# A change to a kernel

A Trainium2 kernel in raw Bass. Each change is traced through the code before it is run; then its result is given, and at the end why.

## The inputs

From the reference program:

~~~python
D_MODEL = 1024
BATCH = 1
SEQ = 1024
DEPTH = 2
DEC_BATCH = 8
DEC_SEQ = 16
PAST_LEN = 512
CHUNK = 64
N_MIXERS = 2
N_A = (DEPTH + 1) // 2
N_B = DEPTH // 2
A_HEADS = 16
A_KV_HEADS = 4
A_HEAD_DIM = D_MODEL // A_HEADS
A_GROUP = A_HEADS // A_KV_HEADS
IDX_HEADS = 8
IDX_DIM = 64
TOPK_MAX = 256
Q_BLOCK = 128
A_SPLITS = [A_HEADS * A_HEAD_DIM, A_KV_HEADS * A_HEAD_DIM, A_KV_HEADS * A_HEAD_DIM,
            IDX_HEADS * IDX_DIM, IDX_DIM, IDX_HEADS]
A_IN = sum(A_SPLITS)
GLA_HEADS = 4
GLA_DK = D_MODEL // 2 // GLA_HEADS
GLA_DV = D_MODEL // GLA_HEADS
GLA_RANK = 16
GLA_TAU = 16.0
GLA_CHUNK = 64
B_SPLITS = [GLA_HEADS * GLA_DK, GLA_HEADS * GLA_DK, GLA_HEADS * GLA_DV, D_MODEL, GLA_RANK]
B_IN = sum(B_SPLITS)
D_FF = 4 * D_MODEL
EPS = 1e-6
kernel_name = 'dsa_gla_streaming_encoder_step'
_drawn_inputs = setup_inputs
def setup_inputs(seed: int = 0) -> dict:
    key = jax.random.key(seed)
    ks = jax.random.split(key, 20)
    f32 = jnp.float32
    nrm = lambda k, shp, s: jax.random.normal(k, shp, f32) * s
    return {
        'x_prompt': nrm(ks[0], (BATCH, SEQ, D_MODEL), 1.0),
        'x_sample': nrm(ks[1], (DEC_BATCH, DEC_SEQ, D_MODEL), 1.0),
        'cache_k': nrm(ks[2], (N_A, DEC_BATCH, PAST_LEN, A_KV_HEADS, A_HEAD_DIM), 1.0),
        'cache_v': nrm(ks[3], (N_A, DEC_BATCH, PAST_LEN, A_KV_HEADS, A_HEAD_DIM), 1.0),
        'cache_kidx': nrm(ks[4], (N_A, DEC_BATCH, PAST_LEN, IDX_DIM), 1.0),
        'state_gla': nrm(ks[5], (N_B, DEC_BATCH, GLA_HEADS, GLA_DK, GLA_DV), 1.0),
        'norm_mix': 1.0 + nrm(ks[6], (DEPTH, D_MODEL), 0.01),
        'norm_ffn': 1.0 + nrm(ks[7], (DEPTH, D_MODEL), 0.01),
        'norm_final': 1.0 + nrm(ks[8], (D_MODEL,), 0.01),
        'a_w_in': nrm(ks[9], (N_A, D_MODEL, A_IN), D_MODEL ** -0.5),
        'a_w_o': nrm(ks[10], (N_A, A_HEADS * A_HEAD_DIM, D_MODEL), (A_HEADS * A_HEAD_DIM) ** -0.5),
        'b_w_in': nrm(ks[11], (N_B, D_MODEL, B_IN), D_MODEL ** -0.5),
        'b_w_a2': nrm(ks[12], (N_B, GLA_RANK, GLA_HEADS * GLA_DK), GLA_RANK ** -0.5),
        'b_b_a': nrm(ks[13], (N_B, GLA_HEADS * GLA_DK), 0.1),
        'b_norm': 1.0 + nrm(ks[14], (N_B, GLA_DV), 0.01),
        'b_w_o': nrm(ks[15], (N_B, GLA_HEADS * GLA_DV, D_MODEL), (GLA_HEADS * GLA_DV) ** -0.5),
        'ffn_w_up': nrm(ks[16], (DEPTH, D_MODEL, D_FF), D_MODEL ** -0.5),
        'ffn_w_down': nrm(ks[17], (DEPTH, D_FF, D_MODEL), D_FF ** -0.5),
    }
def setup_inputs(seed=0):
    import zlib
    import numpy as np
    out = dict(_drawn_inputs(seed))
    spreads = {}
    factors = {}
    for name, (base, spread) in spreads.items():
        noise = np.random.default_rng([zlib.crc32(name.encode()), seed]).standard_normal(out[name].shape)
        drawn = base * np.exp(spread * noise) if base else spread * noise
        out[name] = __import__('jax').numpy.asarray(drawn.astype(out[name].dtype))
    for name, factor in factors.items():
        out[name] = (out[name] * factor).astype(out[name].dtype)
    return out
~~~

## The kernel

This version passes the check below. Parts that the changes do not touch are left out, as marked.

~~~python
from contextlib import ExitStack
import numpy as np
import concourse.bass as bass
from concourse import mybir
F32 = mybir.dt.float32
F32R = mybir.dt.float32r
U32 = mybir.dt.uint32
BF16 = mybir.dt.bfloat16
F16 = mybir.dt.float16
ACT = mybir.ActivationFunctionType
ALU = mybir.AluOpType
AX = mybir.AxisListType
P = 128
D = 1024
KB = D // P
SEQ, DEC_B, DEC_T, PAST = 1024, 8, 16, 512
NT_P = SEQ // P
NT = NT_P + 1
TOK = NT * P
# ... lines 20 to 27 left out
GH, DK, DV, RANK = 4, 128, 256, 16
TAU = 16.0
B_IN = 2 * GH * DK + GH * DV + D + RANK
# ... lines 31 to 40 left out
class Block:
# ... lines 42 to 51 left out
    def sb(self, name, shape, dt=F32):
        return self.ctx.enter_context(self.nc.sbuf_tensor(f"{self.name}_{name}", shape, dt))
    def ps(self, name, shape, dt=F32):
        return self.ctx.enter_context(self.nc.psum_tensor(f"{self.name}_{name}", shape, dt))
    def sem(self, name):
        self.sems.append(self.nc.alloc_semaphore(f"{self.name}_{name}"))
        return self.sems[-1]
# ... lines 59 to 63 left out
class Shared:
    def __init__(self, nc, ctx, name, ident, weights=True, raw0=None):
        def sb(what, shape, dt=F32):
            return ctx.enter_context(nc.sbuf_tensor(f"{name}_{what}", shape, dt))
        self.ident, self.sb = ident, sb
# ... lines 69 to 76 left out
        sb = self.sb
        self.raw = TwoSlots(self.raw0, sb("w_raw1", [P, KB, CW])) if first_raw else sb("w_raw", [P, 2, KB, CW])
        self.whi, self.wlo = sb("w_hi", [P, 2, KB, CW], F32R), sb("w_lo", [P, 2, KB, CW], F32R)
class TokenStage:
    XS = 4
    def __init__(self, b, sh, tag="", src_dram=None, src_sb=None, ready=None, gamma=None, y=None, order=None, banks=None, there=()):
# ... lines 83 to 95 left out
        if self.normed:
# ... lines 97 to 99 left out
            self.mhalf = b.sb(tag + "mhalf", [P, 1])
# ... lines 101 to 109 left out
    def cols(self, t):
        return slice(self.order[t] * P, (self.order[t] + 1) * P)
# ... lines 112 to 141 left out
    def pool_consts(self, e):
        if self.normed:
            e.memset(self.mhalf[:, :], -0.5).then_inc(self.mhalf_ready, 1)
            e.wait_ge(self.mhalf_ready, 1)
    def pool_rstd(self, e, t):
        if self.normed:
            e.wait_ge(self.sumsq_ready, t + 1)
            e.tensor_scalar(self.ms[:, t:t + 1], self.ss[:, t:t + 1], 1.0 / D, EPS, ALU.mult, ALU.add)\
                .then_inc(self.ms_ready, 1)
            e.wait_ge(self.ms_ready, t + 1)
            e.tensor_tensor(self.rstd[:, t:t + 1], self.ms[:, t:t + 1], self.mhalf[:, :], ALU.pow)\
                .then_inc(self.rstd_ready, 1)
    def dve_norm(self, e, t):
        if self.normed:
# ... lines 156 to 164 left out
            e.scalar_tensor_tensor(self.u[:, t % 2, :], self.tile(t), self.rstd[:, t:t + 1], self.g[:, :],
                                   ALU.mult, ALU.mult).then_inc(self.u_ready, 1)
# ... lines 167 to 196 left out
class Gemm:
    NB = 4
    def __init__(self, b, sh, chunks, preset, slot0=0, h=None, residual=None, next_w=None, acc_ring=4, loaded=False, orders=None):
# ... lines 200 to 219 left out
        orders = orders or {}
        for ci, c in enumerate(chunks):
            M = c["w"].shape[1]
            if c["form"] == "T":
                us = [dict(c=ci, g=g, j=j, m=min(P, M - j), n=GW) for g in orders.get(ci, range(NG)) for j in range(0, M, P)]
            else:
                us = [dict(c=ci, g=t // GRP, t=t, m=P, n=M) for t in orders.get(ci, range(NT))]
# ... lines 227 to 232 left out
        self.of = [[u for u in units if u["c"] == ci] for ci in range(len(chunks))]
# ... lines 234 to 248 left out
    def first_part(self, r):
        return (slice(None), self.slot(0), slice(KB // 2 * r, KB // 2 * (r + 1)), slice(0, self.width(0)))
# ... lines 251 to 355 left out
    def dve_evacuate(self, dve, u):
# ... lines 357 to 359 left out
        if u["op"] == "resid":
            cols = self.h[:, u["t"], u["c"] * CW:u["c"] * CW + n]
            if self.residual is not None:
                dve.wait_ge(self.res_in[s], 16 * (i // self.NB + 1))
                dve.tensor_tensor(cols, src, self.res[:, s, 0:n], ALU.add).then_inc(self.unit_out, 1)
            else:
                dve.tensor_tensor(cols, src, cols, ALU.add).then_inc(self.unit_out, 1)
        elif u["op"] == "silu":
            dve.wait_ge(self.sig_done, u["sig_before"] + 1)
            dve.tensor_tensor(self.stage[0:m, s, 0:n], src, self.sig[0:m, s, 0:n], ALU.mult).then_inc(self.unit_out, 1)
        elif u["op"] == "copy":
            dve.tensor_copy(self.stage[0:m, s, 0:n], src).then_inc(self.unit_out, 1)
        else:
            dve.tensor_scalar(self.stage[0:m, s, 0:n], src, u["op"], None, ALU.mult).then_inc(self.unit_out, 1)
# ... lines 374 to 505 left out
def mlp_phase(nc, name, sh, h, w_up, w_down, next_gamma, next_w=None, y=None):
# ... lines 507 to 510 left out
    with Block(nc, name) as b:
# ... lines 512 to 534 left out
        with nc.Block() as block:
# ... lines 536 to 637 left out
            def _(dve):
                def body(i, first, last):
                    for u in range(UU):
                        g, j = u // FB, u % FB
                        dve.wait_ge(relu_done, i * UU + (u + 1))
                        dve.tensor_tensor(sq[:, u % 2, :], relu[:, u % 2, :], relu[:, u % 2, :], ALU.mult)\
# ... lines 644 to 649 left out
                    for v in range(DU):
# ... lines 651 to 653 left out
                        dve.tensor_tensor(cols, dn_acc[:, v % 3, :], cols, ALU.add).then_inc(added, 1)
# ... lines 655 to 676 left out
class Choice:
# ... lines 678 to 684 left out
    def dve_round(self, dve, t):
# ... lines 686 to 692 left out
        self.done[t] = self.done.get(t, 0) + 1
        if self.done[t] == ROUNDS:
            dve.wait_ge(self.replaced, self.rounds)
            dve.tensor_scalar(sc, sc, CUT, NEG, ALU.is_gt, ALU.mult).then_inc(self.bias_done, 1)
# ... lines 697 to 743 left out
class Found:
# ... lines 745 to 747 left out
        self.sums, self.rank, self.mark = b.sb("found_sums", [P, SEQ]), b.sb("found_rank", [P, SEQ], F16), b.sb("found_mark", [P, SEQ], BF16)
# ... lines 749 to 756 left out
    def dve_part(self, dve, i, part):
# ... lines 758 to 760 left out
        sums, rank, mark, at = self.sums[:, 0:L], self.rank[:, 0:L], self.mark[:, 0:L], y.bitcast(F32)
        self.wait(dve)
        if part == 0:
            self.step(dve.tensor_scalar(sums, sc, at, BIG, ALU.is_le, ALU.mult))
            self.wait(dve)
            self.step(dve.tensor_tensor_reduce(sums, sums, sc, 1.0, BIG, ALU.add, ALU.min, self.above[:, 0:1]))
        elif part == 1:
            self.step(dve.tensor_scalar(mark, sc, at, None, ALU.is_gt, ALU.add, accum_out=self.count[:, 0:1]))
# ... lines 769 to 772 left out
        elif part == 2:
            self.step(dve.tensor_scalar(mark, sc, at, None, ALU.is_gt, ALU.add, accum_out=self.count[:, 0:1]))
            self.wait(dve)
            self.step(dve.tensor_scalar(self.need[:, :], self.count[:, :], -1.0, float(TOPK_P), ALU.mult, ALU.add))
            self.step(dve.tensor_scalar(mark, sc, at, None, ALU.is_equal))
        elif part == 3:
            self.step(dve.tensor_tensor_scan(rank, mark, mark, 0.0, ALU.add, ALU.max))
            self.wait(dve)
            self.step(dve.scalar_tensor_tensor(rank, rank, self.need[:, 0:1], mark, ALU.is_gt, ALU.mult))
        else:
            self.step(dve.scalar_tensor_tensor(sc, sc, at, rank, ALU.is_lt, ALU.max))
            self.wait(dve)
            dve.tensor_scalar(sc, sc, NEG, None, ALU.mult).then_inc(self.bias_done, 1)
def project_and_score_phase(nc, name, sh, chunks, slot0, qiT, wt, ki_out, score, cache_ki, ki_new, same_frame, s_bias, found,
# ... lines 787 to 792 left out
    with Block(nc, name) as b:
# ... lines 794 to 803 left out
        qi_s = b.sb("qi_s", [ID, DEC_B, IH, DEC_T])
        ws_raw, ws = b.sb("ws_raw", [P, DEC_B]), b.sb("ws", [P, DEC_B])
# ... lines 806 to 808 left out
        sums = b.ps("sums", [P, 2, 512])
# ... lines 810 to 825 left out
        for x in range(DEC_B):
            steps.append([("s_turn", x + 1, 0)][:x + 1 < DEC_B] + [("s_dots", x, 0)])
# ... lines 828 to 840 left out
        def add_sums():
            took = 0.0
            while to_add:
                plan.append(("s_add", to_add.pop(0)[0], 0))
                took += 1.0
                if plan[-1][1] == DEC_B - 1:
                    plan.append(("s_score", 0, 0))
            return took
        def unit():
# ... lines 850 to 852 left out
            if steps:
                plan.extend(steps[0])
                to_add.extend([x[1], 0] for x in steps[0] if x[0] == "s_dots")
                took += sum(PE_COST.get(x[0], 0.0) for x in steps.pop(0))
# ... lines 857 to 910 left out
        with nc.Block() as block:
            @block.sync
            def _(sp):
# ... lines 914 to 954 left out
                def load_early_q(v):
# ... lines 956 to 958 left out
                    sp.wait_ge(summed, DEC_B)
# ... lines 960 to 967 left out
                for kind, t, ih in plan:
                    if kind == "s_turn" and t + CR < DEC_B:
# ... lines 970 to 972 left out
                    elif kind == "unit":
# ... lines 974 to 976 left out
                        for load in early_after.get(t["i"], ()):
# ... lines 978 to 1003 left out
            def _(pe):
# ... lines 1005 to 1018 left out
                for kind, t, ih in plan:
                    if kind == "unit":
                        gm.pe_unit(pe, t)
                    elif kind == "index":
# ... lines 1023 to 1027 left out
                        for j in range(k):
                            cols = slice(j * L // k, (j + 1) * L // k)
                            for x, keys in enumerate((ki_hi, ki_lo)):
                                mm = pe.matmul(dst[:, j, 0:L // k], q_split[:, NUMBER[t] % 2, ih, :], keys[:, cols],
# ... lines 1032 to 1052 left out
                    elif kind == "s_add":
# ... lines 1054 to 1057 left out
                        pe.matmul(sums[:, 0, 0:PAST], sel[:, t * P:(t + 1) * P], rl[:, m % RR, 0:PAST],
                                  start=(t == 0), stop=(t == DEC_B - 1))
                        pe.matmul(sums[:, 1, 0:DEC_T], sel[:, t * P:(t + 1) * P], rl[:, m % RR, PAST:L_S],
                                  start=(t == 0), stop=(t == DEC_B - 1)).then_inc(summed, 1)
# ... lines 1062 to 1115 left out
            def _(dve):
                se.dve_begin(dve)
                dve.wait_ge(w_loaded, 16)
                dve.tensor_scalar(w[:, :, :], w_raw[:, :, :], IH ** -0.5, None, ALU.mult).then_inc(w_done, 1)
                for r in range(2):
                    dve.wait_ge(ki_hi_done, r + 1)
                    cols = slice(r * 512, (r + 1) * 512)
# ... lines 1123 to 1126 left out
                for kind, t, x in plan:
                    if kind == "s_new":
                        dve.wait_ge(ws_in, 16 * (IH + 1))
                        dve.tensor_scalar(ws[:, :], ws_raw[:, :], IH ** -0.5, None, ALU.mult).then_inc(ws_done, 1)
                        dve.wait_ge(ws_done, 1)
                        dve.wait_ge(sel_zero, 1)
                        dve.tensor_tensor(sel[:, :].rearrange("p (s n) -> p s n", s=DEC_B)[:, :, 0:DEC_T],
                                          ident_of[:, :].unsqueeze(1).broadcast_to([P, DEC_B, DEC_T]),
                                          ws[:, :].unsqueeze(2).broadcast_to([P, DEC_B, DEC_T]), ALU.mult).then_inc(sel_done, 1)
                    elif kind == "s_score":
                        dve.wait_ge(summed, DEC_B)
                        dve.tensor_copy(s_score[:, 0:L_S], sums[:, :, :].rearrange("p j n -> p (j n)")[:, 0:L_S])\
                            .then_inc(s_score_out, 1)
                    elif kind == "s_round":
# ... lines 1141 to 1148 left out
                        if t == S_ROUNDS - 1:
                            dve.wait_ge(s_replaced, S_ROUNDS)
                            dve.tensor_scalar(s_bias[:, :], s_score[:, 0:L_S], CUT, NEG, ALU.is_gt, ALU.mult).then_inc(s_bias_done, 1)
                    elif kind == "index":
# ... lines 1153 to 1155 left out
                        if x == 0:
                            dve.tensor_scalar(sc, rl[:, rn % RR, 0:L], w[:, t, 0:1], None, ALU.mult).then_inc(scored, 1)
                        else:
                            dve.wait_ge(scored, n)
                            dve.scalar_tensor_tensor(sc, rl[:, rn % RR, 0:L], w[:, t, x:x + 1], sc, ALU.mult, ALU.add)\
# ... lines 1161 to 1173 left out
def attention_phase(nc, name, ident, qT, k_out, v_out, score, cache_k, cache_v, k_new, v_new, s_bias, o, found, begun,
                    pre_k, pre_nk, pre_q, spare_w, spare_x, next_w):
    SAMPLE, ORDER = NT_P, ATT_ORDER
    PROMPT = [t for t in ORDER if t != SAMPLE]
    GH4 = HEADS // KVH
    PAIRS, PB, L_S = KVH // 2, PAST // P, PAST + DEC_T
    assert DEC_B * PAIRS == HEADS
# ... lines 1181 to 1186 left out
    stream = lambda n: ((n - start_of[SAMPLE]) // PAIRS, n % PAIRS)
# ... lines 1188 to 1218 left out
    left = [t for t in CHOICE if t not in SEARCHED for _ in range(ROUNDS - begun.get(t, 0))]
# ... lines 1220 to 1230 left out
    with Block(nc, name) as b:
# ... lines 1232 to 1238 left out
        q_s, q_new = b.sb("q_streams", [P, PAIRS, DEC_B, P]), pre_q[:, 0:PAIRS * GH4 * P].rearrange("p (a g n) -> p a g n", a=PAIRS, g=GH4)
# ... lines 1240 to 1246 left out
        nv, ckT = b.sb("new_v", [DEC_T, DEC_B, KVH * HD]), b.sb("cached_kT", [P, 2, PAST])
        open_, none = b.sb("open", [P, T0, T0 * P]), b.sb("none", [P, L_S // 2])
        rows_of = b.sb("rows_of", [P, DEC_B, P], BF16)
# ... lines 1250 to 1261 left out
        ck_in, cv_in = ([b.sem(f"{what}_in{i}") for i in range(SR)] for what in ("ck", "cv"))
        q_hi_done, q_lo_done = b.sem("q_hi_done"), b.sem("q_lo_done")
        qs_done, k_doubled, k_lo_done, new_v_in = b.sem("qs_done"), b.sem("k_doubled"), b.sem("k_lo_done"), b.sem("new_v_in")
# ... lines 1265 to 1270 left out
        with nc.Block() as block:
            @block.sync
            def _(sp):
# ... lines 1274 to 1321 left out
                for i, t in enumerate(ORDER):
# ... lines 1323 to 1330 left out
                    rows = o[SEQ:TOK, :].rearrange("(s t) (a c) -> a t s c", t=DEC_T, a=PAIRS)
                    for r in range(2):
                        for g in range(GH4):
                            p0, c0 = r * HD + g * DEC_T, (r * GH4 + g) * HD
                            tile = ot[p0:p0 + DEC_T, i % 2, :].rearrange("p (s a d) -> p s a d", a=PAIRS, d=HD)
                            for a in range(PAIRS):
                                sp.dma_start(rows[a][:, :, c0:c0 + HD], tile[:, :, a, :]).then_inc(o_stored[i % 2], 16)
# ... lines 1338 to 1361 left out
            def _(pe):
# ... lines 1363 to 1377 left out
                def turn_keys(n):
                    (s, pair), i = stream(n), key_bank[n]
# ... lines 1380 to 1386 left out
                def logits(n):
# ... lines 1388 to 1390 left out
                    if t == SAMPLE:
                        s, pair = stream(n)
                        pe.wait_ge(turned_out, key_bank[n] + 1)
                        if n == 0:
                            pe.wait_ge(qs_done, 2 * PAIRS)
# ... lines 1396 to 1403 left out
                    else:
# ... lines 1405 to 1409 left out
                        for j in range(k):
                            cols = slice(j * L // k, (j + 1) * L // k)
                            for y, keys in enumerate((k_hi, k_lo)):
                                mm = pe.matmul(slot[:, n % 2, j, 0:L // k], q_split[:, x % 2, hd, :],
                                               keys[:, hd // GH4, cols], start=(y == 0), stop=(y == 1))
# ... lines 1415 to 1423 left out
                def stream_values(n):
# ... lines 1425 to 1428 left out
                    s, pair = stream(n)
# ... lines 1430 to 1437 left out
                def values(q, half):
# ... lines 1439 to 1457 left out
                for n in range(-1, N + 8):
# ... lines 1459 to 1468 left out
                    if n in VALUES_AT:
                        values(*VALUES_AT[n])
# ... lines 1471 to 1473 left out
            def _(act):
# ... lines 1475 to 1483 left out
                for pair in range(PAIRS):
                    act.activation(q_s[0:HD, pair, :, 0:HD].rearrange("p b (g t) -> p g b t", t=DEC_T),
                                   q_new[0:HD, pair, :, :].rearrange("p g (b t) -> p g b t", t=DEC_T), ACT.Copy)\
                        .then_inc(qs_done, 1)
# ... lines 1488 to 1498 left out
                def turn_out(n):
                    for x, i in enumerate(bank_of[n]):
# ... lines 1501 to 1509 left out
                        rows = P if (c1 - c0) % P == 0 else c1 - c0
                        cols = max(c1 - c0, P)
                        act.activation(probs_T[0:rows, probs_slot(n), c0:c0 + cols], psT[0:rows, i % 2, 0:cols], ACT.Copy)\
# ... lines 1513 to 1542 left out
            def _(dve):
                def prompt_keys_lo(r):
                    i, cols = prep_bank[r], slice(r * P, (r + 1) * P)
# ... lines 1546 to 1548 left out
                def finish(g):
# ... lines 1550 to 1555 left out
                    if ORDER[i] == SAMPLE:
# ... lines 1557 to 1559 left out
                        for r in range(2):
                            half = slice(r * HD, (r + 1) * HD)
                            src = pv[half, g % 2, :].rearrange("p (h c) -> p h c", h=GH4)
                            dve.tensor_tensor(dst[half], src[:, :, half], by[half], ALU.mult).then_inc(o_done, 1)
                    else:
# ... lines 1565 to 1569 left out
                        dve.tensor_tensor(dst, pv[:, q % 2, 2 * P:4 * P].rearrange("p (x r d) -> p r x d", x=2, r=2), by, ALU.mult)\
                            .then_inc(o_done, 1)
                dve.tensor_copy(rows_of[:, :, :].rearrange("p s (x f) -> p s x f", f=DEC_T),
                                ident[:, :].rearrange("p (s f) -> p s f", f=DEC_T).unsqueeze(2)
                                .broadcast_to([P, DEC_B, P // DEC_T, DEC_T])).then_inc(rows_done, 1)
                dve.wait_ge(qs_zero, 1)
                for pair in range(PAIRS):
                    dve.tensor_copy(q_s[HD:P, pair, :, HD:P].rearrange("p b (g t) -> p g b t", t=DEC_T),
                                    q_new[HD:P, pair, :, :].rearrange("p g (b t) -> p g b t", t=DEC_T)).then_inc(qs_done, 1)
                for n in range(N + 8):
                    if n < N:
# ... lines 1581 to 1595 left out
                        dve.tensor_tensor_reduce(pieces(lg[:, n % LR, 0:L], L), pieces(slot[:, n % 2, :, :], L),
                                                 bias, -1.0, -FILL, ALU.add, ALU.min,
# ... lines 1598 to 1606 left out
def same_frame_table():
    m = np.zeros((2, P, DEC_B, P), np.float32)
    for s in range(DEC_B):
# ... lines 1610 to 1614 left out
def project_and_level_phase(nc, name, sh, chunks, slot0, qT, kT, aT, w_a2, b_a, masks, starts, ends, A_d, qe_d, kdT_d, v, early):
    HW = GH * P
    NL = len(LEVELS)
    XR = 3
    with Block(nc, name) as b:
# ... lines 1620 to 1628 left out
        qe, kd, kdT = b.sb("qe", [P, 2, HW]), b.sb("kd", [P, HW]), b.sb("kdT", [P, 2, HW])
# ... lines 1630 to 1652 left out
        def step(*what):
            plan.append(what)
# ... lines 1655 to 1657 left out
        def prepare(n, upto):
            if n < len(level_list):
                for what in ("dist", "decay", "operands")[:upto]:
                    step(what, n)
# ... lines 1662 to 1684 left out
        with nc.Block() as block:
            @block.sync
            def _(sp):
                def load(t):
                    i, cols = t % 2, slice(t * P, (t + 1) * P)
# ... lines 1690 to 1715 left out
                for kind, x, *_ in plan:
# ... lines 1717 to 1722 left out
                    elif kind == "store":
                        i, rows = x % 2, slice(x * P, (x + 1) * P)
                        sp.wait_ge(g_out, last_g[x] + 1)
                        sp.dma_start(A_d[rows, :], A[:, i, :]).then_inc(A_stored[i], 16)
                        sp.wait_ge(qe_done, x + 1)
                        sp.dma_start(qe_d[rows, :], qe[:, i, :]).then_inc(qe_stored[i], 16)
                        sp.wait_ge(kdT_done, x + 1)
                        sp.dma_start(kdT_d[rows, :], kdT[:, i, :]).then_inc(kdT_stored[i], 16)
# ... lines 1731 to 1738 left out
            def _(pool):
# ... lines 1740 to 1742 left out
                for kind, x, *_ in plan:
                    if kind == "operands":
# ... lines 1745 to 1754 left out
                        pool.tensor_tensor(xs[:, :, 0, :], ks[:, :, 0, :], ds[:, :, 0, :], ALU.mult).then_inc(x_done, 1)
                        pool.tensor_tensor(xs[:, :, 1, :], qs[:, :, 1, :], ds[:, :, 1, :], ALU.mult).then_inc(x_done, 1)
                    elif kind == "decayed":
# ... lines 1758 to 1761 left out
                        pool.tensor_tensor(qe[:, i, :], q[:, i, :, :].rearrange("p h n -> p (h n)"), e_b[:, :], ALU.mult)\
# ... lines 1763 to 1766 left out
                        pool.tensor_tensor(kd[:, :], k[:, i, :, :].rearrange("p h n -> p (h n)"), e_end[:, :], ALU.mult)\
# ... lines 1768 to 1771 left out
            def _(pe):
                for kind, t, *more in plan:
# ... lines 1774 to 1786 left out
                    elif kind == "product":
# ... lines 1788 to 1794 left out
                        for hd in range(GH):
                            cols = slice(hd * P, (hd + 1) * P)
# ... lines 1797 to 1802 left out
                    elif kind == "turn":
# ... lines 1804 to 1806 left out
                        for hd in range(GH):
                            cols = slice(hd * P, (hd + 1) * P)
# ... lines 1809 to 1811 left out
            def _(act):
                gm.act_w_hi(act, 1)
                for kind, t, *_ in plan:
# ... lines 1815 to 1837 left out
                    elif kind == "from_start":
# ... lines 1839 to 1843 left out
                        act.activation(ends[:, GH * t:GH * t + HW // w], bcum[:, t % 2, w - 1::w], ACT.Exp,
# ... lines 1845 to 1850 left out
                    elif kind == "turned":
# ... lines 1852 to 1854 left out
                        act.activation(kdT[:, t % 2, :], tp[:, :], ACT.Copy).then_inc(kdT_done, 1)
            @block.vector
            def _(dve):
                dve.wait_ge(const_in, 16 * 2)
                for kind, t, *more in plan:
                    if kind == "sums":
# ... lines 1861 to 1866 left out
                            dve.wait_ge(eb_done, t - 1)
                            dve.wait_ge(ends_done, t - 1)
                        dve.tensor_tensor_scan(bcum[:, t % 2, :], start[:, int(t == NT_P), :], la[:, :], 0.0, ALU.mult, ALU.add)\
                            .then_inc(b_done, 1)
                    elif kind == "dist":
                        n, (tt, i) = t, level_list[t]
                        w = LEVELS[i]
                        if i == levels_of(tt)[0]:
                            dve.wait_ge(b_done, tt + 1)
                        if n >= 2:
                            dve.wait_ge(dec_done, n - 1)
                        bs, ds = halves(bcum[:, tt % 2, :], w), halves(dist[:, n % 2, :], w)
                        ref = bs[:, :, 0, w - 1:w].broadcast_to([P, HW // (2 * w), w])
                        dve.tensor_tensor(ds[:, :, 0, :], ref, bs[:, :, 0, :], ALU.subtract).then_inc(dist_done, 1)
                        dve.tensor_tensor(ds[:, :, 1, :], bs[:, :, 1, :], ref, ALU.subtract).then_inc(dist_done, 1)
                    elif kind == "product":
                        i, m = more[0], g_no[t, more[0]]
                        dve.wait_ge(g_done, m + 1)
                        mk = mask[:, i, :].unsqueeze(1).broadcast_to([P, GH, P])
                        g, dst = (z.rearrange("p (h n) -> p h n", h=GH) for z in (G[:, m % 2, :], A[:, t % 2, :]))
                        if i == NL:
                            if t >= 2:
                                dve.wait_ge(A_stored[t % 2], 16 * (t // 2))
                            dve.tensor_tensor(dst, g, mk, ALU.mult).then_inc(g_out, 1)
                        else:
                            dve.wait_ge(g_out, m)
                            dve.copy_predicated(dst, mk.bitcast(U32), g).then_inc(g_out, 1)
                    elif kind == "to_end":
                        if t >= 1:
                            dve.wait_ge(eend_done, t)
                        w = P if t < NT_P else DEC_T
                        bs = bcum[:, t % 2, :].rearrange("p (n w) -> p n w", w=w)
                        ref = bs[:, :, w - 1:w].broadcast_to([P, HW // w, w])
                        dve.tensor_tensor(d_end[:, :].rearrange("p (n w) -> p n w", w=w), ref, bs, ALU.subtract)\
                            .then_inc(dend_done, 1)
# ... lines 1902 to 1908 stand in the diff
    gain_no, loads_att, loads_v, n_att, n_v = {}, [], [], [0] * R, [0] * R
# ... lines 1910 to 1923 stand in the diff
        kdT_s, v_s = b.sb("kdT_s", [P, HW]), b.sb("v_s", [P, D])
        S, S_in = b.sb("S", [P, 2, GH, DV]), b.sb("S_in", [P, DEC_B, GH, DV])
        qe_s, kd_s = b.sb("qe_s", [P, DEC_B, GH, 2 * DEC_T]), b.sb("kd_s", [P, 2, HW])
        junk, ss, ms, rstd = b.sb("junk", [P, DV]), b.sb("ss", [P, 2, GH]), b.sb("ms", [P, 2, GH]), b.sb("rstd", [P, 2, GH])
        og = b.sb("og", [P, 2, D])
        op, dS = b.ps("o", [P, 2, GH, DV]), b.ps("dS", [P, GH, DV])
        const_in, sin_in, sample_in = b.sem("const_in"), b.sem("sin_in"), b.sem("sample_in")
        att_in, v_in, g_in = ([b.sem(f"{what}_in{i}") for i in range(R)] for what in ("att", "v", "g"))
        mhalf_done, qs_zero = b.sem("mhalf_done"), b.sem("qs_zero")
        sig_done, silu_done, gate_done = b.sem("sig_done"), b.sem("silu_done"), b.sem("gate_done")
        dS_done, S_done, o_done = b.sem("dS_done"), b.sem("S_done"), b.sem("o_done")
        ss_done, ms_done, rstd_done, og_done = b.sem("ss_done"), b.sem("ms_done"), b.sem("rstd_done"), b.sem("og_done")
        qs_done, kds_done = b.sem("qs_done"), b.sem("kds_done")
# ... lines 1937 to 1942 stand in the diff
                def load(i):
                    t, x = ST_ORDER[i], i % R
                    rw = slice(t * P, (t + 1) * P)
                    if i >= R:
                        sp.wait_ge(o_done, i - R + 1)
                    if i > 0 and t < NT_P:
                        sp.dma_start(kdT[:, x, :], kdT_d[rw, :]).then_inc(att_in[x], 16)
                    for dst, src in ((A, A_d), (qe, qe_d)) if i > 0 else ():
                        sp.dma_start(dst[:, x, :], src[rw, :]).then_inc(att_in[x], 16)
                    if i > 0 and t < NT_P:
                        sp.dma_start(vt[:, x, :], v[rw, :]).then_inc(v_in[x], 16)
                    if i >= R:
                        sp.wait_ge(silu_done, i - R + 1)
                    sp.dma_start(gt[:, x, :], g[rw, :]).then_inc(g_in[x], 16)
                load(0)
                load(1)
                sp.dma_start(rows[:, :], stream_of).then_inc(const_in, 16)
                sp.dma_start(bn[:, :], bc(b_norm, DV)).then_inc(const_in, 16)
                load(2)
                sp.dma_start(kdT_s[:, :], kdT_d[SEQ:TOK, :]).then_inc(sample_in, 16)
                sp.dma_start(v_s[:, :], v[SEQ:TOK, :]).then_inc(sample_in, 16)
                for i in range(R, NT):
                    for s in SIN_BEFORE.get(i, ()):
                        sp.dma_start(S_in[:, s, :, :], state[s].rearrange("h p n -> p h n")).then_inc(sin_in, 16)
                    load(i)
                sp.dma_start(sh.raw0[:, :, :], next_w.rearrange("(k p) n -> p k n", p=P)).then_inc(next_in, 16)
                for t in range(NT_P):
# ... lines 1970 to 1978 stand in the diff
            def _(pool):
                pool.memset(mhalf[:, :], -0.5).then_inc(mhalf_done, 1)
                pool.wait_ge(mhalf_done, 1)
                def gates(i):
                    x = gate[:, i % 2, :]
                    pool.wait_ge(sig_done, i + 1)
                    pool.tensor_tensor(x, x, gt[:, i % R, :], ALU.mult).then_inc(silu_done, 1)
                    if i == 0:
                        pool.wait_ge(const_in, 32)
                    pool.wait_ge(silu_done, i + 1)
                    x = x.rearrange("p (h n) -> p h n", h=GH)
                    pool.tensor_tensor(x, x, bn[:, :].unsqueeze(1).broadcast_to([P, GH, DV]), ALU.mult)\
                        .then_inc(gate_done, 1)
                pool.memset(qe_s[:, :, :, :], 0.0).then_inc(qs_zero, 1)
                gates(0)
                for i in range(NT):
                    pool.wait_ge(ss_done, GH * (i + 1))
                    if i >= 2:
                        pool.wait_ge(og_done, GH * (i - 1))
                    pool.tensor_scalar(ms[:, i % 2, :], ss[:, i % 2, :], 1.0 / DV, EPS, ALU.mult, ALU.add).then_inc(ms_done, 1)
                    pool.wait_ge(ms_done, i + 1)
                    pool.tensor_tensor(rstd[:, i % 2, :], ms[:, i % 2, :], mhalf[:, :], ALU.pow).then_inc(rstd_done, 1)
                    if i + 1 < NT:
                        gates(i + 1)
                    if i == 3:
                        at = ST_PLACE[NT_P]
                        pool.wait_ge(qs_zero, 1)
                        pool.wait_ge(att_in[at % R], loads_att[at])
                        for s in range(DEC_B):
                            cols, to = slice(s * DEC_T, (s + 1) * DEC_T), slice(s % 2 * DEC_T, (s % 2 + 1) * DEC_T)
                            src = qe[:, at % R, :].rearrange("p (h n) -> p h n", h=GH)
# ... lines 2010 to 2017 stand in the diff
                        mm = pe.matmul(dS[:, hd, :], keys[:, hd * P:(hd + 1) * P], values[:, hd * DV:(hd + 1) * DV],
# ... lines 2019 to 2031 stand in the diff
                        pe.wait_ge(sample_in, 32)
                    if i >= 2:
                        pe.wait_ge(og_done, GH * (i - 1))
                        pe.wait_ge(ss_done, GH * (i - 1))
                    for hd in range(GH):
                        cols = slice(hd * P, (hd + 1) * P)
                        vs = (vt[:, i % R, :] if t < NT_P else v_s)[:, hd * DV:(hd + 1) * DV]
                        mm = pe.matmul(op[:, i % 2, hd, :], A[:, i % R, cols], vs, start=True, stop=(t == 0))
                        if 1 <= t < NT_P:
                            if hd == 0:
                                pe.wait_ge(S_done, GH * (gain_no["prompt", t - 1] + 1))
                            mm = pe.matmul(op[:, i % 2, hd, :], qe[:, i % R, cols], S[:, (t - 1) % 2, hd, :],
                                           start=False, stop=True)
                        if t == NT_P:
                            for x in range(2):
                                for j in range(DEC_B // 2):
                                    two = slice(2 * DEC_T * j, 2 * DEC_T * (j + 1))
# ... lines 2049 to 2057 stand in the diff
            @block.scalar
            def _(act):
                def sigmoid(i):
                    act.wait_ge(g_in[i % R], 16 * (i // R + 1))
                    if i >= 2:
                        act.wait_ge(og_done, GH * (i - 1))
                    act.activation(gate[:, i % 2, :], gt[:, i % R, :], ACT.Sigmoid).then_inc(sig_done, 1)
                sigmoid(0)
                for i in range(NT):
                    if i + 1 < NT:
                        sigmoid(i + 1)
                    act.wait_ge(o_done, i + 1)
                    if i >= 2:
                        act.wait_ge(ms_done, i - 1)
                    for hd in range(GH):
                        n = GH * i + hd
                        if n >= 1:
                            act.wait_ge(ss_done, n)
                        act.activation(junk[:, :], op[:, i % 2, hd, :], ACT.Square, accum_out=ss[:, i % 2, hd:hd + 1])\
                            .then_inc(ss_done, 1)
                    if i >= 1:
                        nxt.act_hi(act, i - 1)
                nxt.act_hi(act, NT - 1)
            @block.vector
            def _(dve):
                def states(t):
                    n = gain_no["prompt", t]
                    if t >= 2:
                        dve.wait_ge(o_done, ST_PLACE[t - 1] + 1)
                    for hd in range(GH):
                        if hd % 2 == 0:
                            dve.wait_ge(dS_done, 2 * n + hd // 2 + 1)
                        if t == 0:
                            dve.tensor_copy(S[:, 0, hd, :], dS[:, hd, :]).then_inc(S_done, 1)
                        else:
                            if hd == 0:
                                dve.wait_ge(S_done, GH * (gain_no["prompt", t - 1] + 1))
# ... lines 2095 to 2108 stand in the diff
                    if i >= 2:
                        dve.wait_ge(nxt.t_done, 2 * (i - 1))
                    for hd in range(GH):
# ... lines 2112 to 2122 stand in the diff
                    else:
                        dve.wait_ge(const_in, 32)
                        dve.wait_ge(sample_in, 32)
                        keys_of(0)
                        keys_of(1)
                    if i >= 2:
# ... lines 2129 to 2138 stand in the diff
def level_masks():
    s, t = np.arange(P)[:, None], np.arange(P)[None, :]
    ms = [(s // (2 * w) == t // (2 * w)) & (s % (2 * w) < w) & (t % (2 * w) >= w) for w in LEVELS]
    return np.stack(ms + [s == t]).astype(np.float32)
def scan_starts():
# ... lines 2144 to 2150 stand in the diff
            y_prompt, y_sample, k_prompt, v_prompt, kidx_prompt, gla_prompt,
            k_sample, v_sample, kidx_sample, gla_sample):
    xp, xs = x_prompt[0], x_sample.rearrange("b t d -> (b t) d")
    yp, ys = y_prompt[0], y_sample.rearrange("b t d -> (b t) d")
    def flat(ap, pattern):
        return ap.rearrange(pattern)
    k_p, v_p = (flat(z[0, 0], "s h d -> s (h d)") for z in (k_prompt, v_prompt))
    k_s, v_s = (flat(z[0], "b t h d -> (b t) (h d)") for z in (k_sample, v_sample))
    ki_p, ki_s = kidx_prompt[0, 0], flat(kidx_sample[0], "b t d -> (b t) d")
    c_k, c_v = (flat(z[0], "b s h d -> b s (h d)") for z in (cache_k, cache_v))
    def dram(name, rows, cols):
        return nc.dram_tensor(name, (rows, cols), F32, kind="Internal").ap()
    qT, qiT, wt, o = dram("qT", D, TOK), dram("qiT", IH * ID, TOK), dram("wt", TOK, IH), dram("o", TOK, D)
    gq, gk, ga = dram("gq", GH * DK, TOK), dram("gk", GH * DK, TOK), dram("ga", RANK, TOK)
    gv, gg, hd = dram("gv", TOK, D), dram("gg", TOK, D), dram("hd", TOK, D)
    A_d, qe_d, kdT_d = dram("A", TOK, GH * P), dram("qe", TOK, GH * P), dram("kdT", TOK, GH * P)
    def either(p, s):
        return lambda t: p[t * P:(t + 1) * P, :] if t < NT_P else s[:, :]
    def to_T(dst, r0, cols=CW):
        return lambda u: [(dst[r0 + u["j"]:r0 + u["j"] + u["m"], u["g"] * GW:(u["g"] + 1) * GW],
                           lambda s, m=u["m"]: s[0:m, :])]
    def to_N(tile, c0=0, n=CW, s0=0):
        return lambda u: [(tile(u["t"])[:, c0:c0 + n], lambda s: s[:, s0:s0 + n])]
    def both(f, g):
        return lambda u: f(u) + g(u)
    def chunk(w, c0, n, form, op, out):
        return dict(w=w[:, c0:c0 + n], form=form, op=op, out=out)
    with ExitStack() as ctx:
        ident = ctx.enter_context(nc.sbuf_tensor("ident", [P, P], F32))
        ident_in = ctx.enter_context(nc.semaphore("ident_in"))
        with nc.Block() as block:
            @block.sync
            def _(sp):
                sp.dma_start(ident[:, :], ident_table).then_inc(ident_in, 16)
                sp.wait_ge(ident_in, 16)
# ... lines 2186 to 2192 left out
        rest = [chunk(w0, QW, CW, "N", "copy", to_N(either(k_p, k_s))),
                chunk(w0, QW + KW, CW, "N", "copy", to_N(either(v_p, v_s)))]
        rest += [chunk(w0, c, CW, "T", HD ** -0.5, to_T(qT, c)) for c in range(0, QW, CW)]
        spare, spare_2 = (ctx.enter_context(ExitStack()) for _ in range(2))
        with ExitStack() as scope:
# ... lines 2198 to 2200 left out
            pre = [scope.enter_context(nc.sbuf_tensor(f"pre_{what}", [P, n], F32))
                   for what, n in (("k", PAST // P * KVH * HD), ("nk", 3 * KVH * HD), ("q", DEC_B * (P + DEC_T)))]
# ... lines 2203 to 2209 left out
            attention_phase(nc, "att", ident, qT, k_p, v_p, score, c_k, c_v, k_s, v_s, s_bias, o, found, begun,
# ... lines 2211 to 2218 left out
        early = [ctx.enter_context(nc.sbuf_tensor(f"early_{what}", [P, n], F32))
                 for what, n in (("A", HK), ("qe", HK), ("kdT", HK), ("v", D))]
        ends = ctx.enter_context(nc.sbuf_tensor("ends", [P, GH * (NT_P + DEC_B)], F32))
        with ExitStack() as scope:
# ... lines 2223 to 2233 left out
            project_and_level_phase(nc, "proj1b", sh, rest, len(first) % 2, gq, gk, ga, b_w_a2[0], b_b_a[0],
                                    masks, starts, ends, A_d, qe_d, kdT_d, gv, early)
# ... lines 2236 to 2238 left out
        state_phase(nc, "state", sh, A_d, qe_d, kdT_d, gv, gg, ends, b_norm[0], state_gla[0], stream_of,
# ... lines 2240 to 2247 left out
OUTPUTS = [(1, SEQ, D), (DEC_B, DEC_T, D), (1, 1, SEQ, KVH, HD), (1, 1, SEQ, KVH, HD), (1, 1, SEQ, ID),
           (1, 1, GH, DK, DV), (1, DEC_B, DEC_T, KVH, HD), (1, DEC_B, DEC_T, KVH, HD), (1, DEC_B, DEC_T, ID),
           (1, DEC_B, GH, DK, DV)]
def kernel(**inputs):
# ... lines 2252 to 2254 left out
    arrays = {name: np.ascontiguousarray(inputs[name]) for name in INPUTS}
    arrays |= {"ident": np.eye(P, dtype=np.float32), "same_frame": same_frame_table(), "level_masks": level_masks(),
# ... lines 2257 to 2264 left out
~~~

## The check

Each version is built for the chip and then run in the instruction-level simulator with its race detector on. The run must end, and the outputs must be finite and agree with the reference within bounds. A version can fail by a data race, a semaphore race, a deadlock, NaN or inf, wrong values, a read of memory that it has not written, or a refusal by the build. The simulator fills memory that was never written with NaN and refuses most reads of bytes that still belong to an earlier tile.

## Change 1, to the kernel above

~~~diff
--- before.py
+++ after.py
@@ -1902,7 +1902,7 @@
 ST_ORDER = (0, 1, 2, 3, 4, NT_P, 5, 6, 7)
 ST_PLACE = {t: i for i, t in enumerate(ST_ORDER)}
 SIN_BEFORE = {3: (0, 1, 2), 4: (3, 4, 5), 5: (6, 7)}
-ST_STREAMS = {5: (0, 1, 2), 6: (3, 4, 5), 7: (6, 7)}
+ST_GROUPS = {5: (0, 1, 2), 6: (3, 4, 5), 7: (6, 7)}
 def state_phase(nc, name, sh, A_d, qe_d, kdT_d, v, g, ends, b_norm, state, stream_of, prompt_state, sample_state, next_w, early):
     HW = GH * P
     R = 3
@@ -1910,14 +1910,14 @@
     for i, t in enumerate(ST_ORDER):
         if t < NT_P:
             gain_no["prompt", t] = len(gain_no)
-            for x in ST_STREAMS.get(t, ()):
-                gain_no["stream", x] = len(gain_no)
+            for x in ST_GROUPS.get(t, ()):
+                gain_no["group", x] = len(gain_no)
         n_att[i % R] += 0 if i == 0 else 48 if t < NT_P else 32
         n_v[i % R] += 16 if 0 < i and t < NT_P else 0
         loads_att.append(n_att[i % R])
         loads_v.append(n_v[i % R])
     with Block(nc, name) as b:
-        rows, bn, mhalf = b.sb("rows", [P, DEC_B]), b.sb("bn", [P, DV]), b.sb("mhalf", [P, GH])
+        rows, bn, mhalf = b.sb("rows", [P, 2]), b.sb("bn", [P, DV]), b.sb("mhalf", [P, GH])
         A, qe, kdT, vt = (TwoSlots(tile, *(b.sb(f"{what}{r}", [P, n]) for r in range(1, R)))
                           for tile, what, n in zip(early, ("A", "qe", "kdT", "v"), (HW, HW, HW, D)))
         gt, gate = b.sb("g", [P, R, D]), b.sb("gate", [P, 2, D])
@@ -1937,6 +1937,8 @@
         s_stored, next_in = b.sem("s_stored"), b.sem("next_in")
         nxt = TokenStage(b, sh, tag="next_", src_sb=lambda i: og[:, i % 2, :],
                          ready=lambda e, i: e.wait_ge(og_done, GH * (i + 1)), order=ST_ORDER)
+        def group(n):
+            return n // GH, n % GH
         with nc.Block() as block:
             @block.sync
             def _(sp):
@@ -1970,9 +1972,11 @@
                     if t == NT_P - 1:
                         sp.wait_ge(S_done, GH * (gain_no["prompt", t] + 1))
                         sp.dma_start(prompt_state.rearrange("h p n -> p h n"), S[:, t % 2, :, :]).then_inc(s_stored, 16)
-                    for s in ST_STREAMS.get(t, ()):
-                        sp.wait_ge(S_done, GH * (gain_no["stream", s] + 1))
-                        sp.dma_start(sample_state[s].rearrange("h p n -> p h n"), S_in[:, s, :, :]).then_inc(s_stored, 16)
+                    for n in ST_GROUPS.get(t, ()):
+                        x, hd = group(n)
+                        sp.wait_ge(S_done, GH * (gain_no["group", n] + 1))
+                        sp.dma_start(sample_state.rearrange("(j x) h p n -> x h p j n", x=2)[x, hd],
+                                     S_in[:, x::2, hd, :]).then_inc(s_stored, 16)
                 sp.wait_ge(s_stored, 16 * (DEC_B + 1))
                 sp.wait_ge(next_in, 16)
             @block.gpsimd
@@ -2010,8 +2014,8 @@
                             pool.tensor_copy(qe_s[:, s, :, to], src[:, :, cols]).then_inc(qs_done, 1)
             @block.tensor
             def _(pe):
-                def gains(what, x, keys, values):
-                    n = gain_no[what, x]
+                def gains(t, keys, values):
+                    n = gain_no["prompt", t]
                     for hd in range(GH):
                         if n >= 1 and hd % 2 == 0:
                             pe.wait_ge(S_done, GH * (n - 1) + hd + 2)
@@ -2019,13 +2023,23 @@
                                        start=True, stop=True)
                         if hd % 2 == 1:
                             mm.then_inc(dS_done, 1)
+                def group_gains(g):
+                    n, (x, hd) = gain_no["group", g], group(g)
+                    pe.wait_ge(kds_done, x + 1)
+                    pe.wait_ge(S_done, GH * n)
+                    for j in range(DEC_B // 2):
+                        rows = slice(2 * DEC_T * j, 2 * DEC_T * (j + 1))
+                        mm = pe.matmul(dS[:, j, :], kd_s[rows, x, hd * P:(hd + 1) * P], v_s[rows, hd * DV:(hd + 1) * DV],
+                                       start=True, stop=True)
+                        if j % 2 == 1:
+                            mm.then_inc(dS_done, 1)
                 for i, t in enumerate(ST_ORDER):
                     if i > 0:
                         pe.wait_ge(att_in[i % R], loads_att[i])
                     if t < NT_P:
                         if i > 0:
                             pe.wait_ge(v_in[i % R], loads_v[i])
-                        gains("prompt", t, kdT[:, i % R, :], vt[:, i % R, :])
+                        gains(t, kdT[:, i % R, :], vt[:, i % R, :])
                     else:
                         pe.wait_ge(qs_done, DEC_B)
                         pe.wait_ge(sin_in, 16 * DEC_B)
@@ -2049,9 +2063,8 @@
                                     mm = pe.matmul(op[two, i % 2, hd, :], qe_s[:, 2 * j + x, hd, :],
                                                    S_in[:, 2 * j + x, hd, :], start=False, stop=(x == 1))
                     mm.then_inc(o_done, 1)
-                    for s in ST_STREAMS.get(t, ()):
-                        pe.wait_ge(kds_done, s + 1)
-                        gains("stream", s, kd_s[:, s % 2, :], v_s)
+                    for n in ST_GROUPS.get(t, ()):
+                        group_gains(n)
                     if i >= 1:
                         nxt.pe_transpose(pe, i - 1)
                 nxt.pe_transpose(pe, NT - 1)
@@ -2095,14 +2108,15 @@
                             dve.scalar_tensor_tensor(S[:, t % 2, hd, :], S[:, (t - 1) % 2, hd, :],
                                                      ends[:, GH * t + hd:GH * t + hd + 1], dS[:, hd, :],
                                                      ALU.mult, ALU.add).then_inc(S_done, 1)
-                def stream_states(s):
-                    n = gain_no["stream", s]
-                    for hd in range(GH):
-                        if hd % 2 == 0:
-                            dve.wait_ge(dS_done, 2 * n + hd // 2 + 1)
+                def group_states(g):
+                    n, (x, hd) = gain_no["group", g], group(g)
+                    for j in range(DEC_B // 2):
+                        if j % 2 == 0:
+                            dve.wait_ge(dS_done, 2 * n + j // 2 + 1)
+                        s = 2 * j + x
                         c = GH * NT_P + hd * DEC_B + s
                         dve.scalar_tensor_tensor(S_in[:, s, hd, :], S_in[:, s, hd, :], ends[:, c:c + 1],
-                                                 dS[:, hd, :], ALU.mult, ALU.add).then_inc(S_done, 1)
+                                                 dS[:, j, :], ALU.mult, ALU.add).then_inc(S_done, 1)
                 def post(i):
                     dve.wait_ge(rstd_done, i + 1)
                     dve.wait_ge(gate_done, i + 1)
@@ -2112,11 +2126,8 @@
                         cols = slice(hd * DV, (hd + 1) * DV)
                         dve.scalar_tensor_tensor(og[:, i % 2, cols], op[:, i % 2, hd, :], rstd[:, i % 2, hd:hd + 1],
                                                  gate[:, i % 2, cols], ALU.mult, ALU.mult).then_inc(og_done, 1)
-                def keys_of(s):
-                    if s >= 2:
-                        dve.wait_ge(dS_done, 2 * (gain_no["stream", s - 2] + 1))
-                    dve.tensor_scalar(kd_s[:, s % 2, :], kdT_s[:, :], rows[:, s:s + 1], None, ALU.mult)\
-                        .then_inc(kds_done, 1)
+                def keys_of(x):
+                    dve.tensor_scalar(kd_s[:, x, :], kdT_s[:, :], rows[:, x:x + 1], None, ALU.mult).then_inc(kds_done, 1)
                 for i, t in enumerate(ST_ORDER):
                     if t < NT_P:
                         states(t)
@@ -2129,10 +2140,8 @@
                         nxt.dve_lo(dve, i - 2)
                     if i >= 1:
                         post(i - 1)
-                    for s in ST_STREAMS.get(t, ()):
-                        stream_states(s)
-                        if s + 2 < DEC_B:
-                            keys_of(s + 2)
+                    for n in ST_GROUPS.get(t, ()):
+                        group_states(n)
                 nxt.dve_lo(dve, NT - 2)
                 post(NT - 1)
                 nxt.dve_lo(dve, NT - 1)
@@ -2144,7 +2153,7 @@
     c = np.arange(GH * P)
     return np.stack([c % P != 0, c % DEC_T != 0]).astype(np.float32)
 def stream_rows():
-    return (np.arange(P)[:, None] // DEC_T == np.arange(DEC_B)[None, :]).astype(np.float32)
+    return (np.arange(P)[:, None] // DEC_T % 2 == np.arange(2)[None, :]).astype(np.float32)
 def encoder(nc, x_prompt, x_sample, cache_k, cache_v, cache_kidx, state_gla, norm_mix, norm_ffn, norm_final,
             a_w_in, a_w_o, b_w_in, b_w_a2, b_b_a, b_norm, b_w_o, ffn_w_up, ffn_w_down,
             ident_table, same_frame, masks, starts, stream_of,
~~~

### Trace

1. Hunks in order.
- `ST_STREAMS` becomes `ST_GROUPS`, same numbers; keys of `gain_no` become `("group", x)`.
- `rows` shrinks to `[P, 2]`.
- New `group(n)`: `x = n // 4`, `hd = n % 4`.
- SP store: `S_in[:, x::2, hd, :]` to a rearranged `sample_state`; `S_done`, `s_stored`.
- `gains` keeps only prompt tiles. New `group_gains`: four K=32 matmuls into PSUM `dS[:, j, :]` from `kd_s[rows]`, `v_s[rows]`; `kds_done`, `S_done`, `dS_done`.
- PE loop calls `group_gains` and loses the wait `kds_done >= s + 1`.
- `group_states` updates `S_in[:, 2j+x, hd, :]` from `dS[:, j, :]`.
- `keys_of(x)` loses its `dS_done` wait; the later calls `keys_of(s + 2)` go.
- `stream_rows` becomes a `[P, 2]` parity mask.

2. Numbering. `ST_ORDER = (0,1,2,3,4,8,5,6,7)`. Prompt tiles 0..4 get gains 0..4, tile 5 gets 5, groups 0,1,2 get 6,7,8, tile 6 gets 9, groups 3,4,5 get 10,11,12, tile 7 gets 13, groups 6,7 get 14,15. Each gain still adds 4 to `S_done` (`DEC_B // 2 = 4 = GH`) and 2 to `dS_done` (j = 1, 3). The waits `GH * (n + 1)` and `2 * n + j // 2 + 1` keep their meaning.

3. Mask and keys. `rows[p, x]` is 1 where `p // 16 % 2 == x`; `rows` and `stream_rows` are both `[128, 2]`. The lines that declare `stream_of` are left out. `keys_of(0)` and `keys_of(1)` run once at i = 5, after `const_in >= 32` and `sample_in >= 32`, and write both slots of `kd_s` in full. Was the removed `dS_done` wait needed? It guarded the rewrite of a slot that PE had read; no slot is rewritten now, so it has nothing left to guard. PE waits `kds_done >= x + 1`: 1 for groups 0..3, 2 for groups 4..7. `v_s` was awaited by PE itself at `pe.wait_ge(sample_in, 32)` (i = 5), before group 0 at i = 6.

4. Values. For j, `rows = 32j..32j+32` holds streams 2j and 2j+1; the mask keeps stream 2j + x. So `dS[:, j, :]` is the gain of stream `s = 2 * j + x`, head `hd`. Group 0: x = 0, hd = 0, streams 0,2,4,6. Group 5: x = 1, hd = 1, streams 1,3,5,7. Group 7: x = 1, hd = 3. All 32 pairs (s, hd) appear once, and `c = GH * NT_P + hd * DEC_B + s` uses the same s and hd. The local `rows` inside `group_gains` shadows the tile only there. The arithmetic agrees with the old form.

5. Store. `"(j x) h p n -> x h p j n"` indexed `[x, hd]` gives `[p, j, n] = [128, 4, 256]` with stream 2j + x. The source `S_in[:, x::2, hd, :]` is `[128, 4, 256]`, with the step inside the partition row. The wait `S_done >= 4 * (n + 1)` (28 for group 0, 64 for group 7) covers all four updates, all from DVE. Eight group stores plus the prompt store give 9 × 16 = `16 * (DEC_B + 1)`. Later groups write other `(s, hd)` bytes, disjoint from a store in flight.

6. `S_in` readers. PE reads `S_in` at i = 5 after `sin_in >= 128`. DVE overwrites it after `dS_done >= 13`, posted by a later matmul. The Trainium skill, "TensorE: Matmul & The Clock Gate", states that matmuls start and end in program order, so those reads are finished by then.

7. Reuse of `dS` across engines. `pe.wait_ge(S_done, GH * n)` (24 for group 0) holds all four matmuls until DVE has read the whole previous gain. DVE reads j = 0,1 after `dS_done >= 13` while PE may still write j = 2,3. `dS` is `[P, 4, 256]` fp32, 1 KiB per slice: j = 0,1 fill one 2 KiB bank and j = 2,3 the next (`op` takes 8 KiB, four whole banks, before it). DVE and PE are therefore in different banks. The following prompt gain (n = 9) waits `S_done >= 34` before hd 0 and `36` before hd 2, the counts after j = 1 and j = 3 of group 2. Closed.

8. Deadlock? PE at i = 6 runs gain 5, the output matmuls, then group 0 needs `S_done >= 24`, given by `states(5)`. Group 1 needs 28, from `group_states(0)`, which DVE reaches after `post(5)` and `dve_lo(4)`. These need `o_done >= 6` and transposes up to tile 4, all issued at i ≤ 5. The old `gains("stream")` had the same dependency two counts earlier; the stricter wait only needs j = 2,3 of the previous gain, whose `dS_done` is already posted. No cycle forms.

9. Operand legality. `lhsT = kd_s[32j:32j+32, x, 128 cols]` and `rhs = v_s[32j:32j+32, 256 cols]` start at the same partition: 0, 32, 64, 96. The output starts at partition 0 with M = 128, N = 256. The same TensorE page allows tile positions at 0/32/64/96 that match the operands' start partitions. The operands are legal, j = 3 included, and each matmul is therefore in its own row tile (32j, 0).

10. The four matmuls among themselves. Are j = 0 and j = 1 kept apart? j = 0 is row tile 0 and writes bytes 0..1023 of the first `dS` bank on all 128 partitions. j = 1 is row tile 32 and writes bytes 1024..2047 of the same bank on the same four quadrants. j = 2 and j = 3 (row tiles 64, 96) share the second bank the same way. Both waits of `group_gains` stand before the loop; within it there is only `mm.then_inc(dS_done, 1)` on odd j and no wait. Program order does not separate them: matmuls in different row groups run concurrently, starting a few nanoseconds apart, as the TensorE page cited in step 6 describes. The Trainium skill, "PSUM — Partial Sum Buffer", states that different row tiles must not access one bank at the same time, that software has to synchronise them, and that such a pair, in one tiling mode and one bank × quadrant, raises the collision error. The old stream gains were full K = 128 matmuls in one tile, where queue order sufficed. The existing `op[two, ...]` matmuls are column tiles on disjoint quadrants, which that rule permits. The pair j = 0, j = 1 of group 0 is an unordered PSUM bank conflict.

11. Written bits. Each matmul has `start=True`; j = 1 clears the bank's bits but not the data of j = 0, and nothing accumulates afterwards. No second fault arises there.

12. Weighing. Counts, masks, indices, the store and the cross-engine waits all close. One fault remains and is present on every schedule: at i = 6, `group_gains(0)` issues two row-tile matmuls into one bank with no semaphore between them, and the same pattern repeats in every group. A build refusal of the operands is not indicated by the printed lines. The forecast is a PSUM bank conflict reported as a data race at the matmul into `dS[:, 1, :]` of group 0.

Verdict before the run: it fails with a data race (chance of passing: 17 in 100).

### Result

The version failed with a data race.

~~~text
PsumBankConflict: PSUM bank conflict (core 0): PE WRITE(state_dS) and the earlier PE WRITE(state_dS) both use PSUM bank 4, partitions 0-31, and nothing orders them: the earlier instruction is PE instruction #11448 and engine PE is only synchronized with PE instructions through #11439. PSUM collision: two Tensor Engine matmuls from different row tiles (stationary operands at SBUF partitions 0 and 32, tiling mode 32x128) write the same PSUM bank quadrant (partitions 0-127 and 0-127) without ordering. The PE array runs different row tiles of one tiling mode concurrently; on trn2 this is NRT error 1004 (PSUM_COLLISION) at 4 or more fp32 columns per matmul and silently wrong sums at 1-2 columns.
Prior Instruction I-17448 :  PE Matmult wait:S[state_S_done]>=24 out=[dt.float32@state_dS_set:[[1024, 128], [1, 256]]] in=[dt.float32@state_v_s_set:[[1024, 32], [1, 256]], dt.float32@state_kd_s_set:[[1024, 32], [1, 128]]] start_tensor_calc=True stop_tensor_calc=True tile_size=(32, 128) tile_position=(0, 0) 
Current Instruction I-17449 :  PE Matmult out=[dt.float32@state_dS_set+256:[[1024, 128], [1, 256]]] in=[dt.float32@state_v_s_set+32768:[[1024, 32], [1, 256]], dt.float32@state_kd_s_set+32768:[[1024, 32], [1, 128]]] start_tensor_calc=True stop_tensor_calc=True tile_size=(32, 128) tile_position=(32, 0)  update:S[state_dS_done]++1
~~~

## Trying a fix

Step 10 found it. The message's prior matmul is group 0's `j = 0` (position 0, `state_S_done` >= 24), and its current one is `j = 1` (position 32, offset +256). Both write bank 4. Each bank pair needs a completion wait; `j = 2` and `j = 3` repeat the slip.

~~~diff
--- before.py
+++ after.py
@@ -1934,5 +1934,5 @@
         dS_done, S_done, o_done = b.sem("dS_done"), b.sem("S_done"), b.sem("o_done")
         ss_done, ms_done, rstd_done, og_done = b.sem("ss_done"), b.sem("ms_done"), b.sem("rstd_done"), b.sem("og_done")
-        qs_done, kds_done = b.sem("qs_done"), b.sem("kds_done")
+        qs_done, kds_done, even_done = b.sem("qs_done"), b.sem("kds_done"), b.sem("even_done")
         s_stored, next_in = b.sem("s_stored"), b.sem("next_in")
         nxt = TokenStage(b, sh, tag="next_", src_sb=lambda i: og[:, i % 2, :],
@@ -2030,7 +2030,11 @@
                     for j in range(DEC_B // 2):
                         rows = slice(2 * DEC_T * j, 2 * DEC_T * (j + 1))
+                        if j % 2 == 1:
+                            pe.wait_ge(even_done, 2 * g + j // 2 + 1)
                         mm = pe.matmul(dS[:, j, :], kd_s[rows, x, hd * P:(hd + 1) * P], v_s[rows, hd * DV:(hd + 1) * DV],
                                        start=True, stop=True)
-                        if j % 2 == 1:
+                        if j % 2 == 0:
+                            mm.then_inc(even_done, 1)
+                        else:
                             mm.then_inc(dS_done, 1)
                 for i, t in enumerate(ST_ORDER):
~~~

Each even matmul posts `even_done` on completion, and its odd neighbour waits for `2 * g + j // 2 + 1`: 1 and 2 for group 0, 15 and 16 for group 7. Groups run in order, so no wait can block. `dS_done` keeps its counts, and reuse between groups stays behind `S_done`. The new risks are one more semaphore and a hidden fault in the strided store or later waits; both seem small. Chance of passing: 88 in 100.

The patched version passed the check.

The run confirms the cause and the repair: `even_done` orders `j = 0` before `j = 1` and `j = 2` before `j = 3`, though no run tested either wait alone. The patched version was not run on a chip. The patch cures the fault and keeps the grouped K=32 matmuls. It gives up the overlap within each pair: each new wait does hold PE until the even matmul has completed. That matmul is always issued before the wait, so the wait cannot deadlock, which is all that "no wait can block" may claim. Issuing all even j first, then one wait, then the odd j would also serve; that was not run.

## Why change 1 failed

The rule stands in the message and in the Trainium skill, "PSUM — Partial Sum Buffer": different row tiles of one tiling mode run concurrently and must not write one bank quadrant unordered; the message's pair does so on disjoint columns. The old `gains` wrote the same slices with all 128 operand partitions, one row tile, so queue order protected it. A chip would be harmed: at 256 columns, error 1004 by both sources.

The trace in hindsight. Step 10 decided it. Step 8 holds, but one phrase describes only the first of the two old waits: "the same dependency two counts earlier". The old wait `GH * (n - 1) + hd + 2` at hd 0 is 26 for n = 7 against the new 28, but at hd 2 it was already 28. Step 9 holds: the build accepted the operands. Step 7's bank placement was inferred; the bank in the message confirms it. Step 3 rested on the left-out declaration of `stream_of`. The failing run did not reach the final values of steps 4 and 5; the patched version leaves those lines alone and passed, which bears them out.

To carry over. When a change slices a matmul's operands by partition into K < 128 pieces, map each piece's output to its 2 KiB PSUM bank and quadrants: two different row tiles of one tiling mode that share a bank quadrant need a wait or an explicit drain between them, or separate banks, even on disjoint columns.
